# A change to a kernel

A Trainium2 kernel in raw Bass. Each change is traced through the code before it is run; then its result is given, and at the end why.

## The inputs

From the reference program:

~~~python
D_MODEL = 1024
BATCH = 1
SEQ = 256
DEPTH = 2
GRID_W = 64
CTX_LEN = 256
N_MIXERS = 3
NORM_EPS = 1e-6
CHUNK = 64
GLA_HEADS = 4
GLA_KEY = D_MODEL // 2
GLA_VAL = D_MODEL
GLA_DK = GLA_KEY // GLA_HEADS
GLA_DV = GLA_VAL // GLA_HEADS
GLA_RANK = 16
GLA_GATE_NORM = 16.0
GLA_IN = 2 * GLA_KEY + 2 * GLA_VAL + 2 * GLA_RANK
RW_HEAD = 64
RW_HEADS = D_MODEL // RW_HEAD
RW_DECAY_LORA = 64
RW_A_LORA = 64
RW_G_LORA = 160
RW_GN_EPS = 64e-5
MB_INNER = 2 * D_MODEL
MB_HEADDIM = 64
MB_HEADS = MB_INNER // MB_HEADDIM
MB_GROUPS = 4
MB_HPG = MB_HEADS // MB_GROUPS
MB_STATE = 128
MB_BC = MB_GROUPS * MB_STATE
MB_CONV_W = 5
MB_CONV_CH = MB_INNER + 2 * MB_BC
MB_IN = 2 * MB_INNER + 2 * MB_BC + 2 * MB_HEADS
D_FF = 2816
N_EXPERTS = 8
TOP_K = 2
D_FF_EXPERT = 3584
N_GLA = len(range(0, DEPTH, N_MIXERS))
N_RWKV = len(range(1, DEPTH, N_MIXERS))
N_MAMBA = len(range(2, DEPTH, N_MIXERS))
N_DENSE = len(range(0, DEPTH, 2))
N_MOE = len(range(1, DEPTH, 2))
~~~

The reference program's inputs, by name, type and shape:

~~~text
x: float32 [1, 256, 1024]
c: float32 [1, 1024]
ctx: float32 [1, 256, 1024]
c_ctx: float32 [1024]
mod_w: float32 [2, 1024, 6144]
mod_b: float32 [2, 6144]
norm_g: float32 [2, 4, 1024]
gla_w_in: float32 [1, 1024, 3104]
gla_w_g2: float32 [1, 2, 16, 512]
gla_b_g: float32 [1, 2, 512]
gla_norm_g: float32 [1, 256]
gla_w_out: float32 [1, 1024, 1024]
rw_mu: float32 [1, 6, 1024]
rw_w_rkv: float32 [1, 3, 1024, 1024]
rw_w_o: float32 [1, 1024, 1024]
rw_w0: float32 [1, 2, 1024]
rw_w1: float32 [1, 2, 1024, 64]
rw_w2: float32 [1, 2, 64, 1024]
rw_a0: float32 [1, 2, 1024]
rw_a1: float32 [1, 2, 1024, 64]
rw_a2: float32 [1, 2, 64, 1024]
rw_g1: float32 [1, 1024, 160]
rw_g2: float32 [1, 160, 1024]
rw_k_k: float32 [1, 1024]
rw_k_a: float32 [1, 1024]
rw_r_k: float32 [1, 16, 64]
rw_ln_g: float32 [1, 1024]
rw_ln_b: float32 [1, 1024]
mb_w_in: float32 [0, 1024, 5184]
mb_conv_w: float32 [0, 5, 3072]
mb_conv_b: float32 [0, 3072]
mb_dt_bias: float32 [0, 2, 32]
mb_a_log: float32 [0, 2, 32]
mb_d: float32 [0, 32]
mb_norm_g: float32 [0, 2048]
mb_w_out: float32 [0, 2048, 1024]
ff_w_gu: float32 [1, 1024, 5632]
ff_w_d: float32 [1, 2816, 1024]
moe_router: float32 [1, 1024, 8]
moe_w_gu: float32 [1, 8, 1024, 7168]
moe_w_d: float32 [1, 8, 3584, 1024]
~~~

## The kernel

This version passes the check below. Parts that the changes do not touch are left out, as marked.

~~~python
import concourse.bass as bass
from concourse import mybir
from contextlib import ExitStack
import itertools
import numpy as np
F32 = mybir.dt.float32
ALU = mybir.AluOpType
ACT = mybir.ActivationFunctionType
AX = mybir.AxisListType
P = 128
D = 1024
KT = D // P
# ... lines 13 to 68 left out
NE, FE = 8, 3584
# ... lines 70 to 89 left out
GCOLS = 896
GT_N = GCOLS // P
GROUPS = FE // GCOLS
BLOCK = GCOLS // 2
GU_UNITS, WD_UNITS = 2 * GROUPS * 4, FE // SEG
UNIT_SLOT, UNIT_RING = 2 * D, 18
GROUP_DOWN = [[u for u in range(WD_UNITS) if (2 * u + 1) // GT_N == g] for g in range(GROUPS)]
NEED = [unit for g in range(GROUPS)
        for unit in [("gu", 8 * g + kp) for kp in range(4)] + [("wd", u) for u in (GROUP_DOWN[g - 1] if g else [])]
        + [("gu", 8 * g + 4 + kp) for kp in range(4)]] + [("wd", u) for u in GROUP_DOWN[GROUPS - 1]]
# ... lines 100 to 102 left out
def hybrid_backbone(nc, A, out):
    ctx = ExitStack()
    with ctx:
# ... lines 106 to 127 left out
        banks = ctx.enter_context(nc.psum_tensor("banks", [P, 8 * 512], F32))
        ps = [banks[:, 512 * i:512 * i + 512] for i in range(8)]
# ... lines 130 to 280 left out
        S = {n: sem(n) for n in (
            "x_in ctx_in x_norm vec_in small_in consts zeroed "
            "ff_mm x_t x_t_out vec_t vec_out csil csil_zero mod_mm mod_copy mod_sel mod_add mod_out "
            "sq_ready sq_used std_ready nt_ready h_ready post_done "
            "pj pj_out gla_prep_v gla_prep_s kd_t kd_t_out "
            "att att_out att_m sup snew sinter y_out fn_sq fn_ss fn_std fn_done "
# ... lines 287 to 300 left out
        def light_groups(n):
            return GROUPS * LIGHT.index(n)
# ... lines 303 to 629 left out
        def _(pe):
# ... lines 631 to 635 left out
            def spin(bank, n):
                for _ in range(n):
                    T.matmul(bank[:, 0:P], ident[:, :], ident[:, :], start=True, stop=True, skip_group_check=True)
# ... lines 639 to 694 left out
            for k in range(3, KT):
                mod_step(0, k, ps[6])
                if k >= 5:
                    spin(ps[7], 5 if k == 5 else 3)
            mod_select(0, ps[6])
            spin(ps[7], 5)
# ... lines 701 to 759 left out
            spin(ps[7], 11)
# ... lines 761 to 769 left out
            spin(ps[6], 13)
# ... lines 771 to 838 left out
            spin(ff_bank("c", 0), 20)
# ... lines 840 to 854 left out
            for q in range(FQ):
# ... lines 856 to 868 left out
                if q == 0:
                    spin(ff_bank("c", 0), 11)
# ... lines 871 to 1052 left out
            for sg in range(2):
# ... lines 1054 to 1060 left out
                spin(ps[2], 18 if sg == 0 else 15)
# ... lines 1062 to 1066 left out
                if sg == 0:
                    spin(ps[0], 30)
# ... lines 1069 to 1091 left out
                if p == 4:
                    pe.wait_ge(S["var_std"], 1)
                gate(p)
            pe.wait_ge(S["head_sets"], 3)
            pe.wait_ge(S["var_rcp"], 1)
            for p in range(HP):
                T.matmul(spread_bank(p), HEAD_SPREAD[0:2 * HP, p, :], HEAD_RSTD[0:2 * HP, :], start=True,
                         stop=True).then_inc(S["spread"], 1)
            assert tile[0] % 6 == 3
            for i in range(4):
                arrived(pe, first["rw_o"] + i)
                w = slot(first["rw_o"] + i, KT)
                for j in range(2):
                    b = next_bank()
                    if 2 * i + j >= 2:
                        stat(7, 2 * i + j - 2, SEG)
                    for k in range(KT):
                        if i + j == 0:
                            pe.wait_ge(S["o_in"], k + 1)
                            if k == 2:
                                gate(6)
                                gate(7)
                        ins = T.matmul(by_chunk(b), w[:, k, j * P:j * P + P], YY[:, :, k, :],
                                       start=(k == 0), stop=(k == KT - 1))
                    ins.then_inc(S["pj"], 1)
            stat(7, 6, SEG)
            stat(7, 7, SEG)
            pe.wait_ge(S["pj_out"], tile[0])
            spin(ps[0], 12)
            norm_stats(8, SEG)
            pe.wait_ge(S["post_done"], 4 * KT)
            for q in range(4):
                for k in range(4 * (q % 2), 4 * (q % 2) + 4):
                    ins = T.transpose(ps[q][:, (k % 4) * P:(k % 4) * P + P],
                                      X[:, k, SEG + q // 2 * P:SEG + q // 2 * P + P], ident[:, :])
                ins.then_inc(S["res_t"], 1)
            spin(ps[5], 19)
            pe.wait_ge(S["h_ready"], 5 * KT)
            pe.wait_ge(S["consts"], 10)
            pe.wait_ge(S["rt_in"], 16)
            for t in range(2):
                for k in range(KT):
                    ins = T.matmul(ps[4][:, t * NE:t * NE + NE], H3[:, k, t * P:t * P + P], RT[:, k, :],
                                   start=(k == 0), stop=(k == KT - 1))
            ins.then_inc(S["logits"], 1)
            for q in range(4):
                if q >= 2:
                    pe.wait_ge(S["h_tm_out"], q - 1)
                for k in range(4 * (q % 2), 4 * (q % 2) + 4):
                    ins = T.transpose(ps[6 + q % 2][:, (k % 4) * P:(k % 4) * P + P],
                                      H3[:, k, q // 2 * P:q // 2 * P + P], ident[:, :])
                ins.then_inc(S["h_tm"], 1)
            pe.wait_ge(S["sel"], 2)
            T.matmul(ps[5][:, 0:NE], BEFORE[:, :], SEL[:, 0, :], start=True, stop=True)
            T.matmul(ps[5][:, NE:2 * NE], ones[:, :], SEL[:, 0, :], start=True, stop=False)
            T.matmul(ps[5][:, NE:2 * NE], BEFORE[:, :], SEL[:, 1, :], start=False, stop=True)
            for t in range(2):
                ins = T.matmul(ps[5][:, 2 * NE:3 * NE], ones[:, :], SEL[:, t, :], start=(t == 0), stop=(t == 1))
            ins.then_inc(S["pos"], 1)
            pe.wait_ge(S["gain_diag"], 1)
            for h in range(2):
                pe.wait_ge(S["h_tm_out"], h + 3)
                T.matmul(ps[6 + h][:, :], ones[:, :], GAIN_DIAG[:, 4 * h:4 * h + 4, :],
                         start=True, stop=True).then_inc(S["gain_mm"], 1)
            def scatter(n, q, cap):
                if q < 2:
                    pe.wait_ge(S["yd_out"], 2 * n + 2)
                    pe.wait_ge(S["pwt_out"], n)
                    pe.wait_ge(S["sc_out"], 4 * n)
                else:
                    pe.wait_ge(S["sc_out"], 4 * n + q - 1)
                t, h = q // 2, q % 2
                rows = slots_at(h, cap)
                T.matmul(ps[4 + h][:, :], PWT[rows, t * P:t * P + P], YS[rows, 512 * h:512 * h + 512],
                         start=True, stop=True).then_inc(S["sc"], 1)
            def turned_products(half, kp, w):
                for kk in range(2):
                    for h in range(2):
                        ins = T.matmul(ps[2 * half][slots_at(h, CH), 0:BLOCK], XG[:, 2 * kp + kk, 0:CH],
                                       w[:, kk, BLOCK * h:BLOCK * h + BLOCK], start=(kp == 0 and kk == 0),
# ... lines 1172 to 1177 stand in the diff
                for c, h, col, rows in [x for ab in zip(tiles[:half], tiles[half:]) for x in ab]:
                    ins = T.matmul(turned_at(c, h)[rows, :], HID_TM[slots_at(h, CH), col:col + rows.stop - rows.start],
                                   ident[slots_at(h, CH), slots_at(h, CH)], start=True, stop=True, skip_group_check=True)
                ins.then_inc(S["hid_t"], 1)
            def item(n, first, cap=CAP, cap_before=CAP):
                pe.wait_ge(S["pg"], 4 * n + 2)
                pe.wait_ge(S["pwt_out"], n)
                pe.wait_ge(S["sc_out"], 4 * n if first else 4 * n + 4)
                for q in range(2):
                    for k in range(4 * q, 4 * q + 4):
                        for t in range(2):
                            ins = T.matmul(ps[4 + q][:, (k % 4) * CAP:(k % 4) * CAP + cap], HTM[:, t, k * P:k * P + P],
                                           PG[:, t, 0:cap], start=(t == 0), stop=(t == 1))
                    ins.then_inc(S["xg"], 1)
                light = first and cap == CH
                if first and n == 0:
                    pe.wait_ge(S["res_out"], 4)
                    pe.wait_ge(S["gain_out"], 2)
# ... lines 1196 to 1201 stand in the diff
                        pe.wait_ge(S["hh"], 2 * GROUPS * n + 2 * g + 2)
                        w = unit_view("wd", u, i)
                        for k in range(2):
                            for h in range(2):
                                ins = T.matmul(ps[6 + h][slots_at(h, cap), :], HX[:, 2 * u + k, 0:cap], w[:, k, 512 * h:512 * h + 512],
                                               start=(u == 0 and k == 0), stop=(u == WD_UNITS - 1 and k == 1))
                        ins.then_inc(S["unit_used"], 1)
                for g in range(GROUPS):
                    for half in range(2):
                        if half and g:
                            down_units(g - 1)
                        pe.wait_ge(S["sil" if half == 0 else "hh"], 2 * GROUPS * n + 2 * g)
                        for kp in range(4):
                            u = 8 * g + 4 * half + kp
                            i = unit_slot(n, "gu", u, first)
                            pe.wait_ge(unit_in[i], unit_landed(n, "gu", u, first))
                            if g == 0 and half == 0 and kp % 2 == 0:
                                pe.wait_ge(S["xg_out"], 2 * n + kp // 2 + 1)
                            w = unit_view("gu", u, i)
                            if light:
                                ins = turned_products(half, kp, w)
                            for c, kk in [(c, kk) for c in range(0 if light else GT_N) for kk in range(2)]:
                                bank = ps[2 * half + c // 4]
                                for h in range(2):
                                    ins = T.matmul(bank[CH * h:CH * h + CH, (c % 4) * CAP:(c % 4) * CAP + cap],
                                                   w[:, kk, c * P + CH * h:c * P + CH * h + CH], XG[:, 2 * kp + kk, 0:cap],
                                                   start=(kp == 0 and kk == 0 and c % 4 == 0), stop=(kp == 3 and kk == 1),
                                                   skip_group_check=True)
                            ins.then_inc(S["unit_used"], 1)
                            if light and g and u % 8 == 0:
                                turn_back(n, g - 1)
                    if first:
                        scatter(n, g, cap_before)
                pe.wait_ge(S["sc_out"], 4 * n + 3)
                pe.wait_ge(S["pg"], 4 * n + 4)
                for t in range(2):
                    ins = T.transpose(ps[4][0:cap, t * P:t * P + P], PW[:, t, 0:cap], ident[:, :])
                    if cap == CH:
                        ins = T.matmul(ps[4][slots_at(1, cap), t * P:t * P + P], PW[:, t, 0:cap], ident[:, :],
                                       start=True, stop=True, skip_group_check=True)
                ins.then_inc(S["pwt"], 1)
                down_units(GROUPS - 1)
            for n in range(NE):
                item(n, True, CAPS[n], CAPS[max(n - 1, 0)])
            for q in range(4):
                scatter(NE, q, CAPS[NE - 1])
            def more(x, n):
                item(n, False)
                for q in range(4):
                    scatter(n + 1, q, CAP)
            items = second_items(pe, more)
        @block.scalar
        def _(act):
            C = nc.scalar
            n_link = [0]
            def link(ins):
                n_link[0] += 1
                ins.then_inc(S["s_chain"], 1)
                act.wait_ge(S["s_chain"], n_link[0])
            def square(n, k, v, width):
                if KT * (n - 1) + k >= 2:
                    act.wait_ge(S["sq_used"], KT * (n - 1) + k - 1)
                dst = sq[:, (k % 2) * TOK:(k % 2) * TOK + width]
                if len(v.shape) == 3:
                    dst = dst.rearrange("p (s c) -> p s c", s=v.shape[1])
                C.activation(dst, v, ACT.Square).then_inc(S["sq_ready"], 1)
            def root(n, width, bank=7):
                act.wait_ge(S["sq_used"], KT * n)
                C.activation(std[:, 0:width], ps[bank][:, 0:width], ACT.Sqrt, scale=1.0 / D, bias=EPS).then_inc(S["std_ready"], 1)
            def norm_stats(n, src, width, posts=None, bank=7):
                for k in range(KT):
                    if posts is not None:
                        act.wait_ge(S["post_done"], posts + k + 1)
                    square(n, k, src[:, k, :], width)
                root(n, width, bank)
            def modulate(m, dst, layer, sub, segs, src=None):
                for k in range(KT):
                    act.wait_ge(S["nt_ready"], KT * m + k + 1)
                    for q, sg in enumerate(segs):
                        v = ntmp[:, (k % 2) * TOK:(k % 2) * TOK + TOK] if src is None else src[:, k, :]
# ... lines 1282 to 1551 left out
            def item(n, first, cap):
# ... lines 1553 to 1555 left out
                for g in range(GROUPS):
                    act.wait_ge(S["unit_used"], unit_done(n, "gu", 8 * g + 3))
                    act.wait_ge(S["hh"], 2 * GROUPS * n + 2 * g)
# ... lines 1559 to 1584 left out
        def _(dve):
# ... lines 1586 to 1961 left out
                Vv.tensor_tensor(w["S"], src, over(LM[l][d]), ALU.mult).then_inc(zv_s[d], 1)
# ... lines 1963 to 2153 left out
                Vv.tensor_tensor(v, v, ps[4 + q % 2][:, :], ALU.add).then_inc(S["sc_out"], 1)
# ... lines 2155 to 2166 left out
            def hidden(n, first, cap):
                for g in range(GROUPS):
                    dve.wait_ge(S["sil"], 2 * GROUPS * n + 2 * g + 2)
# ... lines 2170 to 2242 left out
~~~

## The check

Each version is built for the chip and then run in the instruction-level simulator with its race detector on. The run must end, and the outputs must be finite and agree with the reference within bounds. A version can fail by a data race, a semaphore race, a deadlock, NaN or inf, wrong values, a read of memory that it has not written, or a refusal by the build. The simulator fills memory that was never written with NaN and refuses most reads of bytes that still belong to an earlier tile.

## Change 1, to the kernel above

~~~diff
--- before.py
+++ after.py
@@ -1172,6 +1172,8 @@
                                        stop=(kp == 3 and kk == 1), skip_group_check=True)
                 return ins
             def turn_back(n, g):
+                if g == GROUPS - 1:
+                    spin(ps[5], 4)
                 pe.wait_ge(S["hid_tm"], light_groups(n) + g + 1)
                 tiles = list(turned_tiles())
                 half = len(tiles) // 2
@@ -1196,6 +1198,7 @@
                 def down_units(g):
                     if light and g == GROUPS - 1:
                         turn_back(n, g)
+                        spin(ps[4], 5)
                     for u in GROUP_DOWN[g]:
                         i = unit_slot(n, "wd", u, first)
                         pe.wait_ge(unit_in[i], unit_landed(n, "wd", u, first))
~~~

### Trace

1. Hunks in order.
   - Hunk 1: at the head of `turn_back(n, g)`, when `g == GROUPS - 1`, `spin(ps[5], 4)` is added. That is four PE matmuls into `ps[5][:, 0:P]`, placed before the `hid_tm` wait, with no semaphore.
   - Hunk 2: in `down_units`, in the `light and g == GROUPS - 1` branch, `spin(ps[4], 5)` is added after `turn_back(n, g)`. That is five matmuls into `ps[4][:, 0:P]`, with no semaphore.

2. Constants. `GCOLS` = 896 and `FE` = 3584, so `GROUPS` = 4 and the condition is g == 3. `turn_back(n, g - 1)` inside the group loop passes 0, 1, 2 for g = 1, 2, 3, so none of those calls spins. Only the call from `down_units(GROUPS - 1)` passes 3. Both spins therefore run once per light item, at its end.

3. Operand legality. `spin` is `T.matmul(bank[:, 0:P], ident[:, :], ident[:, :], start=True, stop=True, skip_group_check=True)`. The output is 128 fp32 columns, 512 bytes, inside one 2 KiB bank. `ident` was already read by earlier spins and transposes. The form is legal.

4. PE order at the end of a light item. At g = 3, half 1: `down_units(2)`, four gu units, then `scatter(n, 3, cap_before)`. Next come `pe.wait_ge(S["sc_out"], 4 * n + 3)`, `pe.wait_ge(S["pg"], 4 * n + 4)`, the `PW` transposes into `ps[4]` columns 0 to 255 with `pwt` incremented, and `down_units(3)`. That enters `turn_back(n, 3)`, whose first instructions are now the four matmuls into `ps[5]`.

5. Who still owns `ps[5]` there? `scatter` with q = 3 has h = 1 and writes all 512 columns of `ps[5]`, incrementing `sc`. DVE reads it by `Vv.tensor_tensor(v, v, ps[4 + q % 2][:, :], ALU.add).then_inc(S["sc_out"], 1)`, with q % 2 = 1.

6. Which `sc_out` value means that this read is over? Scatter q = 2 waits `4 * n + q - 1` = 4n+1, which frees `ps[4]` after q = 0's read. Scatter q = 3 waits 4n+2, which frees `ps[5]` after q = 1's. So the read of q makes the count 4n+q+1, and q = 3's makes it 4n+4. For n = 0 the values are 1, 2, 3, 4; for n = 3 they are 13, 14, 15, 16; for n = 7 they are 29, 30, 31, 32.

7. Does PE reach 4n+4 before the spin? The wait ahead of it is `4 * n + 3`, covering q = 2's read of `ps[4]`, just enough for the transposes. The value 4n+4 is first awaited by the next `item`, whose `4 * n` with n+1 is that number, or by scatter (n+1, 0). Both come after `down_units(3)`. At n = 0, PE passes at 3 while q = 3's read makes 4.

8. Could another wait stand in? `pg` at 4n+4 signals that `PW` is ready; its incrementer is left out. The printed lines tie it to `PW`, not to the reading of `ps[5]`. The `hid_tm` wait comes after this spin, so it cannot order it. PE's own order puts the spin after scatter 3's matmul, but says nothing about the DVE read that follows that matmul.

9. Consequence at `ps[5]`. The spin can begin soon after the transposes, while DVE is reading or has yet to read the scatter product. The Trainium skill's PSUM page says TensorE writing against VectorE reading one bank and quadrant at once is a `PSUM_COLLISION`, and that nothing arbitrates. If the spin lands first, columns 0 to 127 become identity rows and are added to the result. No printed wait closes this.

10. `ps[4]` in hunk 2. Its last writer is the `PW` transpose pair. Its copy is announced by `pwt_out`, and the next printed wait on that is `pe.wait_ge(S["pwt_out"], n)` in item n+1, where n counts up by one. The spin on columns 0 to 127 stands before it. Is the copy ordered by `hid_tm` >= `light_groups(n) + 4`? That would need the copy to precede group 3's `hid_tm`; those lines are left out. This place stays open and may be a second race.

11. Other neighbours. Down products live in `ps[6 + h]` and gate/up products in `ps[0]` and `ps[2]`; the spins touch neither. `turned_at`'s banks are not printed. No count changes, so no wait is starved.

12. Weighing. The `ps[5]` spin against the DVE read of scatter 3 is the earliest fault, present from item 0 if light, and unordered by any printed wait. The possible overwrite of the `PW` turn in `ps[4]` follows it. Wrong sums would be a result of the same overlap, but the race is met first. The residual doubt is a hidden ordering through `pg`. The forecast is a data race on PSUM bank 5.

Verdict before the run: it fails with a data race (chance of passing: 8 in 100).

### Result

The version failed with a data race.

~~~text
PsumBankConflict: PSUM bank conflict (core 0): DVE READ(banks) and the earlier PE WRITE(banks) both use PSUM bank 5, partitions 0-31, and nothing orders them: the earlier instruction is PE instruction #6923 and engine DVE is only synchronized with PE instructions through #6915.
Prior Instruction I-11385 :  PE Matmult out=[dt.float32@banks_set+2560:[[4096, 128], [1, 128]]] in=[dt.float32@ident_set:[[128, 128], [1, 128]], dt.float32@ident_set:[[128, 128], [1, 128]]] start_tensor_calc=True stop_tensor_calc=True tile_size=(128, 128) tile_position=(0, 0) 
Current Instruction I-20749 : DVE TensorTensor wait:S[sc]>=4 out=[dt.float32@ring_arena_set+26512:[[44288, 128], [1, 512]]] in=[dt.float32@ring_arena_set+26512:[[44288, 128], [1, 512]], dt.float32@banks_set+2560:[[4096, 128], [1, 512]]] op=AluOpType.add  update:S[sc_out]++1
~~~

## Trying a fix

Step 7 found it: PE #6923 is an added bank 5 spin; the DVE add waiting for `S[sc]>=4` is scatter 3's at n = 0, ordered only through PE #6915. Step 10's bank 4 spin is likely exposed too. Each spin needs a bank whose reads PE has already awaited.

~~~diff
--- before.py
+++ after.py
@@ -1174,5 +1174,5 @@
             def turn_back(n, g):
                 if g == GROUPS - 1:
-                    spin(ps[5], 4)
+                    spin(ps[1], 4)
                 pe.wait_ge(S["hid_tm"], light_groups(n) + g + 1)
                 tiles = list(turned_tiles())
@@ -1199,5 +1199,5 @@
                     if light and g == GROUPS - 1:
                         turn_back(n, g)
-                        spin(ps[4], 5)
+                        spin(ps[2], 5)
                     for u in GROUP_DOWN[g]:
                         i = unit_slot(n, "wd", u, first)
~~~

Light products use `ps[0]` and `ps[2]`; bank 1 likely holds only turned tiles, and `hh` at 2 * GROUPS * n + 6 covers group 2's. The `hid_tm` wait inside `turn_back` likely follows the last read of `ps[2]`, before the second spin. Every count stays as it was. The risk is an unprinted `turned_at` bank or a late reader of `ps[2]`; both look unlikely. Chance of passing: 87 in 100.

The patched version passed the check.

The run confirms that both spins are ordered in `ps[1]` and `ps[2]`; the patched version was not run on a chip. The patch cures the fault: both spins keep their place and number, no wait is added, and nothing is given up but the banks. That both banks are free was partly a guess at left-out lines. The move out of `ps[4]` was not tested alone, so its need is unproven.

## Why change 1 failed

The rule that decides the case is that accesses of two engines to one PSUM bank and quadrant must be ordered, even for filler whose product nobody reads. The Trainium skill's PSUM page makes this a harm on the chip too: overlap raises `PSUM_COLLISION` and spoils the reads, and a spin landing before the read would replace 128 columns of the product. Before the change, no printed PE line names `ps[5]` between the last scatter of an item and the next wait for the fourth read; the banks of `turned_at` are left out. Not run on a chip.

The trace in hindsight. The forecast was right. Steps 4 to 7 decided it.

Step 10 is short in "Its last writer is the `PW` transpose pair": for a light item `cap == CH` adds two matmuls into `ps[4]`, so four instructions write it. If #6915 is the scatter matmul, 6915 + 4 + 4 = 6923, the number reported. The spin's presence in the failing run settles the "if light" of step 12 for item 0.

Step 8's doubt about `pg` is settled by the message: nothing orders the pair.

Step 10's second suspicion, `spin(ps[4], 5)` against the copy of the turned `PW`, rested on left-out lines and stays unsettled, since the failing run stopped at bank 5. The patched version does not have that access; its spin goes to `ps[2]`.

To carry over. When filler matmuls are added to a PSUM bank, find the last access by another engine to the quadrants of that bank that the filler writes, and the semaphore value it leaves. Then check that PE has waited for that value, or for another that can only follow it, and not just for the one before it, which may free only the neighbouring bank.
